# A change to a kernel

A Trainium2 kernel in raw Bass. Each change is traced through the code before it is run; then its result is given, and at the end why.

## The inputs

From the reference program:

~~~python
D_MODEL = 1024
BATCH = 1
SEQ = 256
DEPTH = 2
HEAD_DIM = 64
MIX_WIDTH = D_MODEL
N_HEADS_A = (MIX_WIDTH // 2) // (2 * HEAD_DIM)
DV_A = 2 * HEAD_DIM
N_HEADS_B = (MIX_WIDTH // 2) // HEAD_DIM
DILATED_PATTERNS = ((128, 1), (512, 4), (2048, 16))
N_HEADS_C = (MIX_WIDTH // 2) // HEAD_DIM
MOBA_BLOCK = 256
MOBA_TOPK = 3
MOBA_Q_CHUNK = 16
N_HEADS_D = (MIX_WIDTH // 2) // HEAD_DIM
FORGET_BIAS_INIT = 4.0
Q_BLOCK = 128
NUM_BUCKETS = 32
MAX_DISTANCE = 128
N_BIAS_HEADS = max(N_HEADS_A + N_HEADS_B, N_HEADS_C)
D_FF = -(-8 * D_MODEL // (3 * 256)) * 256
LN_EPS = 1e-5
DEEPNORM_ALPHA = (2 * DEPTH) ** 0.25
DEEPNORM_BETA = (8 * DEPTH) ** -0.25
ATTN_SCALE = HEAD_DIM ** -0.5
AB_SIZES = [N_HEADS_A * 2 * HEAD_DIM, N_HEADS_A * 2 * HEAD_DIM, N_HEADS_A * DV_A,
            N_HEADS_B * HEAD_DIM, N_HEADS_B * HEAD_DIM, N_HEADS_B * HEAD_DIM]
CD_SIZES = [N_HEADS_C * HEAD_DIM] * 3 + [N_HEADS_D * HEAD_DIM] * 3 + [N_HEADS_D]
IN_AB = sum(AB_SIZES)
NA_KH = 8
def setup_inputs(seed=0):
    out = dict(first_inputs(seed))
    for name, value in second_inputs(seed + 1).items():
        if name != "x":
            out[name + "_2"] = value
    return out
def setup_inputs(seed=0):
    import zlib
    import numpy as np
    out = dict(_drawn_inputs(seed))
    spreads = {}
    factors = {'b_ada': 3.955,
     'diff_subln_g': 8.0,
     'forget_b': 32.056,
     'b_ada_2': 2.797,
     'norm_g_2': 8.0,
     'qk_norm_g_2': 8.0,
     'na_rpb_2': 8.0,
     'wa_sink_2': 8.0}
    for name, (base, spread) in spreads.items():
        noise = np.random.default_rng([zlib.crc32(name.encode()), seed]).standard_normal(out[name].shape)
        drawn = base * np.exp(spread * noise) if base else spread * noise
        out[name] = jnp.asarray(drawn.astype(out[name].dtype))
    for name, factor in factors.items():
        out[name] = (out[name] * factor).astype(out[name].dtype)
    return out
~~~

## The kernel

This version passes the check below. Parts that the changes do not touch are left out, as marked.

~~~python
from contextlib import ExitStack
import numpy as np
import concourse.bass as bass
from concourse import mybir
F32 = mybir.dt.float32
F32R = mybir.dt.float32r
ALU = mybir.AluOpType
ACT = mybir.ActivationFunctionType
AX = mybir.AxisListType
P = 128
D = 1024
NT = D // P
T = 256
DFF = 2816
NF = DFF // P
DEPTH = 2
HD = 64
CW = 256
KC = 8
PIECE = 2
SPLIT = 4
# ... lines 22 to 31 left out
AK = KC * CW // AW
AG = KC // AK
# ... lines 34 to 49 left out
    for kv in range(2):
# ... lines 51 to 87 left out
    def __init__(self, sem, credit=0):
        self.sem, self.total, self.credit = sem, credit, credit
    def take(self, n):
        at = self.total
        self.total += n
        return at
class At:
    def __init__(self, reg, u, unroll, n):
        self.reg, self.u, self.unroll, self.n = reg, u, unroll, n
    def __call__(self, f):
        first = f(self.u)
        if self.reg is None:
            return first
        steps = [f(self.u + self.unroll * k) for k in range(self.n)]
        by = steps[1] - steps[0]
        assert all(b - a == by for a, b in zip(steps, steps[1:])), steps
        return self.reg * by + first if by else first
def each(eng, lo, hi, unroll, body, chain=None, links=0):
    for s in range(lo, hi):
        body(At(None, s, 1, 1))
class Chain:
    def __init__(self, eng, sem):
        self.eng, self.sem, self.k, self.reg, self.per = eng, sem, 0, None, 0
# ... lines 111 to 119 left out
    def wait(self, k):
        self.eng.wait_ge(self.sem, self.reg * self.per + k if self.reg is not None else k)
    def link(self, ins):
        self.wait(self.mark(ins))
class Chunk:
    def __init__(self, n, kind, weight, k0, kt, c0, cw, order):
        self.n, self.kind, self.weight = n, kind, weight
        self.k0, self.kt, self.c0, self.cw, self.order = k0, kt, c0, cw, order
        self.pieces = []
class Piece:
    def __init__(self, g, chunk, k0, kt):
        self.g, self.chunk, self.k0, self.kt = g, chunk, k0, kt
class Stage:
    def __init__(self, kind, *, ada=None, bias=None, bias_in=None, chunks=None, diff=None,
                 first=None, gain=None, gain_b=None, gate=None, groups=None, h_wait=None, half=None, hidden=None,
                 hi=None, host=None, items=None, koff=None, ktile=None, last_ln=None, layer=None, hosted=None,
# ... lines 136 to 142 stand in the diff
        self.hi, self.host, self.items, self.koff, self.ktile = hi, host, items, koff, ktile
        self.last_ln, self.layer, self.hosted, self.mm, self.n = last_ln, layer, hosted, mm, n
        self.name, self.nblk, self.need, self.normed, self.o_wait, self.out = name, nblk, need, normed, o_wait, out
        self.pairs, self.q_in, self.qoff, self.qtile, self.ready = pairs, q_in, qoff, qtile, ready
        self.rmm, self.ro, self.root, self.rows, self.sums, self.scale = rmm, ro, root, rows, sums, scale
# ... lines 148 to 154 stand in the diff
class Item:
    def __init__(self, what, chunk, grp, host, n):
        self.what, self.chunk, self.grp, self.host, self.n = what, chunk, grp, host, n
class Rows:
    def __init__(self, chunks, host, grp):
        self.chunks, self.host, self.grp = chunks, host, grp
class Half:
    def __init__(self, n, p, qt, nb, q, k, qoff, koff, vblk, vcol, vw, vrow, bias, sink, diff, out):
        self.n, self.p, self.qt, self.nb, self.q, self.k = n, p, qt, nb, q, k
        self.qoff, self.koff, self.vblk, self.vcol, self.vw, self.vrow = qoff, koff, vblk, vcol, vw, vrow
# ... lines 165 to 167 left out
class Step:
    def __init__(self, g, u, host, gg, ug):
        self.g, self.u, self.host, self.gg, self.ug = g, u, host, gg, ug
# ... lines 171 to 174 left out
def _build(nc, ctx, a, c, out):
# ... lines 176 to 180 left out
    HH = sb("H_hi", [P, NT, 2 * T], F32R)
    HL = sb("H_lo", [P, NT, 2 * T], F32R)
    RAWS = sb("raw_weights", [P, RAW, KC * CW])
    WH = sb("weight_hi", [P, SPLIT, PIECE * CW], F32R)
    WL = sb("weight_lo", [P, SPLIT, PIECE * CW], F32R)
# ... lines 186 to 222 left out
    AH = region("hidden_hi", [P, NF, 2 * T], F32R)
    AL = region("hidden_lo", [P, NF, 2 * T], F32R)
# ... lines 225 to 264 left out
    BANK = [ctx.enter_context(nc.psum_tensor(f"bank{b}", [P, 512], F32)) for b in range(8)]
    PAIR = [(BANK[0], BANK[1]), (BANK[2], BANK[3])]
# ... lines 267 to 273 left out
    lo_done = (sem("lo_done_even"), sem("lo_done_odd"))
# ... lines 275 to 295 left out
    qn_sq, qn_sums, qn_root = Tally(sem("qknorm_sq")), Tally(sem("qknorm_sums")), Tally(sem("qknorm_root"))
# ... lines 297 to 301 left out
    second = Tally(sem("second_map_scaled"))
# ... lines 303 to 309 left out
    CHUNKS, PIECES, GROUPS, ADA = [], [], [], []
# ... lines 311 to 314 left out
    def chunk(kind, w, k0, kt, c0, cw=CW, order=None):
        ch = Chunk(len(CHUNKS), kind, w, k0, kt, c0, cw, order)
# ... lines 317 to 332 left out
    ADA_CHUNKS = [24, 24, 36, 36]
    def vectors(ch):
        m, at = ch.order
        return 1 if m < 2 or (m == 3 and at * AW >= 5 * D) else 2
    def ada_chunk():
        m, k = ada_at["m"], ada_at["c"]
        ch = chunk("a", view(W["ada"][m]), AK * (k % AG), AK, AW * (k // AG), AW, order=(m, k // AG))
        ADA.append(ch)
        ada_at["c"] += 1
        if ada_at["c"] == ADA_CHUNKS[m]:
            ada_at.update(m=m + 1, c=0)
        return ch
    PLAN = []
# ... lines 346 to 362 left out
    def item_tiles(it):
        kind = it.what[0]
        return [12] if kind == "kv" else [(0 if kind == "q" else 8) + it.what[1] + j for j in range(2)] \
            if kind in "qk" else []
    def add(kind, **k):
        now = dict(h_wait=h_ready.total, o_wait=o_done.total, x=x_ready.total,
                   bias_in=bias_in.total, last_ln=False)
        PLAN.append(Stage(kind, **{**now, **k}))
        return PLAN[-1]
    def ada_run(n):
        add("ada", chunks=[ada_chunk() for _ in range(n)], hosted=len(ADA))
    def need(ada, last):
        n = sum(ADA_CHUNKS[:ada]) + D // CW * (last + 1)
        assert n <= len(ADA), (n, len(ADA))
        return n // AG
    def mod(kind, ada, shift, scale, n, gain=None, gain_b=None, last_ln=False):
        s = add(kind, ada=ada, shift=shift, scale=scale, n=n, gain=gain, gain_b=gain_b, last_ln=last_ln,
                need=None if last_ln else need(ada, max(shift, scale)))
        if kind != "mod":
# ... lines 382 to 384 left out
            if kind == "ln":
                s.mean, s.cen = mean_mm.take(1), centred.take(8)
        if kind == "ln":
            s.x_out = x_ready.take(1)
        if not last_ln:
            s.src = mod_src.take(8) if kind != "mod" else None
            s.hi, s.t2, s.h = (t.take(8) for t in (mod_hi, mod_t2, h_ready))
    def ffn(w_in, w_out, n, ada, gate, half, hosted, first):
# ... lines 393 to 400 stand in the diff
            ready=act_ready.take(11), host=host)
        groups = []
        for m in range(4):
            cs = [chunk("g", view(w_out), k, min(KC, NF - k), CW * m) for k in range(0, NF, KC)]
            groups.append(Rows(chunks=cs, host=ada_chunk() if steps[-1].host and m < 3 else None,
                               grp=group("dve")))
        add("proj", n=n, groups=groups, ada=ada, gate=gate, half=half, hidden=True, first=first,
            ready=act_ready.total, x_out=x_ready.take(1),
            need=need(ada, gate))
    def w_out(w, n, ada, gate, first, hosted):
        groups = [Rows(chunks=[chunk("g", view(w), 0, KC, CW * m)], host=ada_chunk() if m < hosted else None,
                       grp=group("dve")) for m in range(4)]
        all_hosted = len(ADA) if ada == 3 else None
        add("proj", hosted=all_hosted, n=n, groups=groups, ada=ada, gate=gate, half=False, hidden=False, first=first,
            ready=o_done.total, x_out=x_ready.take(1),
            need=need(ada, gate))
    def qkv(w, items, n, hosted, q_n, layer):
        st = add("qkv", n=n, items=[], ready=h_ready.total, first=n == T, layer=layer)
        for c0, what in items:
            if what[0] == "forget":
# ... lines 421 to 427 stand in the diff
        if layer >= 2:
            st.sq, st.sums, st.root, st.rstd = qn_sq.take(13), qn_sums.take(13), qn_root.take(4), qn_rstd.take(4)
            st.rows = {t: q_n if t < 8 else n for t in range(13)}
            st.mm, st.take = {}, {}
            for at in sorted(QK_AT):
                for what in QK_AT[at]:
                    if what[0] in ("spread", "rope", "dup"):
                        st.mm[what], st.take[what] = qn_mm.take(1), qn_read.take(1)
            st.bias_in = bias_in.total + 16 * 34
        st.hosted = len(ADA)
        state.update(q_in=st.done, normed=None, hosted=st.hosted)
    def heads(qtile, ktile, vcol, out, bias, sink=None, diff=False, nblk=lambda qt: 4, qoff=0, koff=0, vblk=0,
              vrow=640, vw=P):
        return [Half(n=0, p=p, qt=qt, nb=nblk(qt), q=qtile(p), k=ktile(p), qoff=qoff, koff=koff, vblk=vblk,
                     vcol=vcol(p), vw=vw, vrow=vrow, bias=bias and (lambda hh, p=p, qt=qt: bias(p, hh, qt)),
                     sink=None if sink is None else sink(p), diff=diff, out=out(p))
                for p in range(4) for qt in range(2)]
    def attention(halves, sub=None):
        s = add("attn", halves=halves, sub=sub, **state)
        s.bias_in = bias_in.total
        for n, h in enumerate(halves):
# ... lines 449 to 451 left out
            h.sk = sink_done.take(2) if h.sink is not None else None
            h.pb = probs.take(h.units)
            h.second = second.take(1) if h.diff else None
            h.pv = pv_done.take(1)
            h.o = o_done.take(1) if h.qt else o_done.total
        for n, h in enumerate(halves):
            h.tu, h.cp = turned.take(h.slots), copied.take(h.slots)
            if sub and n == sub[1]:
                s.sub_cp = copied.take(2)
        at = 0
        for h in halves:
            h.pt = at
            at += h.slots
    def causal_heads(q, k, vcol, out_tile, bias, diff=False):
# ... lines 466 to 486 left out
    qkv(a["w_in_cd"][0],
# ... lines 488 to 490 left out
    add("bias", what="t5", rows=(12, 8), take=bias_in.take(16 * 9))
    attention(causal_heads(0, 0, 0, 0, t5(lambda p, hh: 2 * p + hh))
              + causal_heads(4, 4, 512, 4, lambda p, hh, qt: CAUSAL[:, T - P * (qt + 1):T]))
    FORGET = PLAN[-1].halves[8:]
    w_out(a["w_o"][1], T, 1, 2, True, 3)
    mod("ln", 1, 3, 4, T, gain=16, gain_b=48)
    ffn(a["w_ffn_in"][1], a["w_ffn_out"][1], T, 1, 5, False, True, True)
    mod("ln", 1, 0, 0, T, gain=24, gain_b=56, last_ln=True)
    for l in range(DEPTH):
        last = l == DEPTH - 1
        n = 2 * T
        mod("rms", 2 + l, 0, 1, n, gain=64 + 24 * l)
        ffn(a["w_ffn_up_2"][l, 0], a["w_ffn_down_2"][l, 0], n, 2 + l, 2, True, True, False)
        mod("rms", 2 + l, 3, 4, n, gain=64 + 24 * l + 8)
        qkv(a["w_in_2"][l],
            [(1024, ("k", 0)), (2048, ("kv",)), (1280, ("k", 2)), (512, ("q", 4)), (768, ("q", 6)), (0, ("q", 0)),
             (256, ("q", 2)), (1536, ("v", 0)), (1792, ("v", 256))], n, 2 if last else 5, T if last else n, 2 + l)
        add("bias", what="na", layer=l, take=bias_in.take(16 * 34))
        state["normed"] = qn_read.total
        halves = heads(lambda p: p, lambda p: p, lambda p: P * p, lambda p: p,
                       lambda p, hh, qt: BT[:, 512 * (2 * p + hh) + T * qt:512 * (2 * p + hh) + T * qt + T])
        halves += heads(lambda p: 4 + p, lambda p: 5 + p // 2, lambda p: 512 + HD * (p // 2), lambda p: 4 + p,
                        lambda p, hh, qt: WINDOW[:, qt, :], sink=lambda p: 8 * l + 2 * p, vw=HD)
        if not last:
            one = dict(nblk=lambda qt: 2, qoff=T, koff=T, vblk=2, bias=None)
            halves += heads(lambda p: p, lambda p: p, lambda p: P * p, lambda p: p, **one)
            halves += heads(lambda p: 4 + p, lambda p: 5 + p // 2, lambda p: 512 + HD * (p // 2), lambda p: 4 + p,
                            sink=lambda p: 8 * l + 2 * p, vw=HD, **one)
        attention(halves)
        n2 = T if last else 2 * T
        w_out(a["w_out_2"][l], n2, 2 + l, 5, False, 4)
        mod("rms", 2 + l, 6, 7, n2, gain=64 + 24 * l + 16)
# ... lines 523 to 528 stand in the diff
        eng.wait_ge(landed[f(at.u).n % RAW], at(lambda s: 16 * (f(s).n // RAW + 1)))
    def wait_split(eng, at, f):
        eng.wait_ge(lo_done[f(at.u).g % 2], at(lambda s: f(s).g // 2 + 1))
    def split_low(eng, at, f):
        p = f(at.u)
        ch = p.chunk
# ... lines 535 to 539 left out
    def ahead(at, f, split, late):
        p = f(at.u)
        if p.g + SPLIT >= len(PIECES):
            return
        if PIECES[p.g + SPLIT].chunk.n - p.chunk.n > RAW:
            late.append(p.g + SPLIT)
        else:
            split(at, lambda s: PIECES[f(s).g + SPLIT])
    def wait_slot(eng, at, f):
        if f(at.u).n < RAW:
            return
        before = lambda s: CHUNKS[f(s).n - RAW]
        if before(at.u).kind == "g":
            wait_split(eng, at, lambda s: before(s).pieces[-2])
            if at.reg is not None:
                eng.sem_inc(sp_waited, 1)
            wait_split(eng, at, lambda s: before(s).pieces[-1])
        else:
            eng.wait_ge(ada_used, at(lambda s: before(s).raw_order + 1))
        if at.reg is not None:
            eng.sem_inc(sp_waited, 1)
    def unroll(s):
        return 4 if s.host else 2
# ... lines 563 to 568 left out
    def _(sp):
        def load(at, f):
            ch = f(at.u)
            wait_slot(sp, at, f)
            src = ch.weight[:, ch.k0:ch.k0 + ch.kt, bass.ds(at(lambda s: f(s).c0), ch.cw)]
            sp.dma_start(raw_ap(ch.n, ch.kt, ch.cw), src).then_inc(landed[ch.n % RAW], 16)
        def load_one(ch):
            load(At(None, 0, 1, 1), lambda s: ch)
# ... lines 577 to 585 stand in the diff
            step(At(None, 10, 1, 1))
        def bias(s, part, parts):
            if part == 0:
                sp.wait_ge(skew_out, 48)
                sp.wait_ge(region_free, 1)
                sp.wait_ge(h_ready.sem, s.h_wait)
                if s.what == "na":
                    sp.wait_ge(na_out, 16)
            if s.what == "t5":
# ... lines 595 to 600 left out
            else:
                tiles, row = [], NA_ROWS * NA_WIDTH
                for q in range(4):
                    half, qt = q % 2, q // 2
                    for h in range(NA_H):
                        src = bass.AP(na_dram.tensor, (s.layer * NA_H + h) * row + (3 - q) * NA_WIDTH + 63,
# ... lines 607 to 609 left out
                if part == 0:
# ... lines 611 to 614 left out
            for dst, src in tiles[len(tiles) * part // parts:len(tiles) * (part + 1) // parts]:
                sp.dma_start(dst, src).then_inc(bias_in.sem, 16)
        for s, after in zip(PLAN, PLAN[1:] + [None]):
            if s.kind == "ada":
# ... lines 619 to 641 left out
    def _(pool):
# ... lines 643 to 680 left out
        def ffn_in(s):
            def step(at):
                t = at(lambda k: 2 * k)
                pool.wait_ge(act_hi.sem, at(lambda k: s.hi + k + 1))
                pool.tensor_tensor(AL[:, bass.ds(t, 2), 0:s.n], T2[:, :, 0:s.n],
                                   AH[:, bass.ds(t, 2), 0:s.n].bitcast(F32), ALU.subtract
                                   ).then_inc(act_ready.sem, 1)
            each(pool, 0, 10, unroll(s), step)
            step(At(None, 10, 1, 1))
        for s in PLAN:
# ... lines 691 to 701 left out
            elif s.kind == "attn":
                if s.sub:
# ... lines 704 to 707 left out
    def _(pe):
        closed, one = {"at": 0}, At(None, 0, 1, 1)
        def mm(o, w, x, start, stop):
            return pe.matmul(o, w, x, start=start, stop=stop, skip_group_check=True)
        def product(o, kt, wh, wl, xh, xl, start, stop):
            mm(o, wh, xh, start, False)
            mm(o, wh, xl, False, False)
            return mm(o, wl, xh, False, stop)
        def ada(at, f):
            close(f(at.u).raw_order)
# ... lines 718 to 721 left out
        def sum_rows(g):
            nv = vectors(ADA[AG * g])
# ... lines 724 to 728 left out
                    ins = mm(B_ADA[:, j * nv + v:j * nv + v + 1],
                             ACC[:, g % 2, v, j * P:(j + 1) * P], ones[:, 0:1], True, True)
            ins.then_inc(ada_sum, 1)
        def wait_bank(at, f):
            g = f(at.u)
# ... lines 734 to 742 stand in the diff
                for k in range(pc.kt):
                    kk = k_base + pc.k0 + k
                    if ready:
                        ready(kk)
                    for j in range(width):
                        ins = product(PAIR[grp.n % 2][j][:, 0:n], kk, wh[:, k, j * P:(j + 1) * P],
                                      wl[:, k, j * P:(j + 1) * P], xh[:, kk, 0:n], xl[:, kk, 0:n],
                                      kk == 0, kk == kt_all - 1)
                    if left:
                        ins = left(wh, wl, k, kk)
                ins.then_inc(piece_used.sem, 1)
                if hook:
                    hook(i)
        def tokens(ch, grp, n, col, cw, bank_of, at_col):
            def part(wh, wl, k, kk):
                for tt in range(n // P):
                    o = bank_of(tt)[:, at_col(tt):at_col(tt) + cw]
                    first = kk == 0 and at_col(tt) == 0
                    h, lo = HH[:, kk, tt * P:(tt + 1) * P], HL[:, kk, tt * P:(tt + 1) * P]
                    mm(o, h, wh[:, k, col:col + cw], first, False)
                    mm(o, h, wl[:, k, col:col + cw], False, False)
                    ins = mm(o, lo, wh[:, k, col:col + cw], False, kk == KC - 1)
                return ins
            return part
        def modulated(last):
            return lambda kk: pe.wait_ge(h_ready.sem, last - NT + kk + 1)
        def qk_norm(s, i, j):
            for what in QK_AT.get((i, j), ()):
                kind, t = what
                if kind == "sums":
                    if t:
                        pe.wait_ge(qn_root.sem, s.root + t)
                    for k, tile in enumerate(ROUNDS[t]):
                        pe.wait_ge(qn_sq.sem, s.sq + ROUND_END[t] - len(ROUNDS[t]) + k + 1)
# ... lines 777 to 779 left out
                elif kind in ("spread", "rope", "dup"):
                    pe.wait_ge(qn_read.sem, s.take[what] - 1)
                    o = B_T[s.take[what] % 2]
                    if kind == "spread":
                        (r, k), w = place(t), s.rows[t]
                        pe.wait_ge(spread_in, 16 * 5 * (s.layer - 1))
# ... lines 786 to 788 left out
                    elif kind == "rope":
                        pe.wait_ge(qn_read.sem, s.take["spread", t] + 1)
                        ins = mm(o[:, 0:T], rotate[:, :], qk_tile(t)[:, 0:T], True, True)
                    else:
                        pe.wait_ge(qn_read.sem, s.take["rope", 12] + 1)
                        ins = mm(o[:, :], dup[t][:, :], KB[:, 4, :], True, True)
                    ins.then_inc(qn_mm.sem, 1)
# ... lines 796 to 802 stand in the diff
                    for k in range(KC):
                        ins = product(B_STAT[0:8, 0:T], k, FH[:, k, :], FL[:, k, :], HH[:, k, 0:T], HL[:, k, 0:T],
# ... lines 805 to 833 stand in the diff
        def proj(s, norm):
            xh, xl, kt = (AH, AL, NF) if s.hidden else (HH, HL, NT)
            if not s.hidden:
                pe.wait_ge(o_done.sem, s.ready)
            def hidden(kk):
                if kk % 2 == 0:
                    pe.wait_ge(act_ready.sem, s.ready - NF // 2 + kk // 2 + 1)
            def two(at):
                for b in range(2):
                    grp = lambda k: s.groups[2 * k + b]
                    wait_bank(at, lambda k: grp(k).grp)
                    for j in range(len(grp(0).chunks)):
                        features(at, lambda k: grp(k).chunks[j], grp(at.u).grp, kt, KC * j, xh, xl, s.n,
                                 ready=hidden if s.hidden and at.u == 0 and b == 0 else None)
                    if grp(at.u).host:
                        ada(at, lambda k: grp(k).host)
                    if b or at.u:
                        sums(norm, 2 * at.u + b - 1, s.groups[2 * at.u + b - 1].grp.done)
            for k in range(2):
                two(At(None, k, 1, 1))
            if s.hosted:
                close(s.hosted)
        def setup():
# ... lines 857 to 866 left out
            for i, b in enumerate(TURN_BANKS):
# ... lines 868 to 902 left out
        def attn(s):
# ... lines 904 to 961 left out
            pe.wait_ge(ada_out, s.hosted // AG)
# ... lines 963 to 981 left out
        for before, s, after in zip([None] + PLAN, PLAN, PLAN[1:] + [None]):
# ... lines 983 to 1001 left out
    def _(act):
        chain = Chain(act, act_chain)
        late = list(range(SPLIT))
        one = At(None, 0, 1, 1)
        def split(at, f):
            p = f(at.u)
            ch = p.chunk
            wait_landed(act, at, lambda s: f(s).chunk)
# ... lines 1010 to 1055 left out
        def squares(s, m, done):
            if s.kind == "rms":
# ... lines 1058 to 1060 left out
        def stats(s, before):
            act.wait_ge(x_ready.sem, s.x)
            for t in range(6 if s.kind == "rms" and before.kind == "proj" else 0, NT):
                if s.kind == "ln":
# ... lines 1065 to 1067 left out
            bank, eps = (B_T[0], EPS[:, 0:1]) if s.kind == "ln" else (B_STAT, EPS[:, 1:2])
            act.activation(RB[:, 0:s.n], bank[:, 0:s.n], ACT.Sqrt, bias=eps, scale=1.0 / D).then_inc(rstd_sq.sem, 1)
        def modulate(s):
            act.wait_ge(ada_out, s.need)
            ad = AD[s.ada]
            def tile(at):
                par, t = at.u % 2, at(lambda k: k)
                if s.kind != "mod":
                    act.wait_ge(mod_src.sem, at(lambda k: s.src + k + 1))
                wait_apart(act, h_ready.sem, at(lambda k: s.h + k - 1), act_waited)
                for v in range(s.n // T):
                    cols = slice(v * T, v * T + T)
                    src = T1[:, par, cols] if s.kind == "rms" else \
                        X[:, bass.ds(t, 1), cols].rearrange("p o n -> p (o n)")
                    sc = GS[:, bass.ds(t, 1), v] if s.kind == "rms" else ad[:, bass.ds(at(lambda k: 8 * s.scale + k), 1), v]
# ... lines 1083 to 1088 stand in the diff
            for j, t in enumerate(item_tiles(it)):
                (r, k), w = place(t), s.rows[t]
                if r:
                    act.wait_ge(qn_sums.sem, s.sums + ROUND_END[r - 1])
                act.activation(SQUARES[k][:, 0:w], pair[j][:, 0:w], ACT.Square).then_inc(qn_sq.sem, 1)
        def qk_roots(s, i, j):
# ... lines 1095 to 1100 left out
                    act.activation(RB[rows, :], B_STAT[rows, :], ACT.Sqrt, bias=EPS[rows, 1:2], scale=1.0 / HD
                                   ).then_inc(qn_root.sem, 1)
        def qkv(s):
            if s.layer == 0:
                act.wait_ge(skew_out, 48)
            for i, it in enumerate(s.items):
# ... lines 1107 to 1113 stand in the diff
                used(one, lambda _: it.chunk.pieces[-1])
                pair, kind, n = PAIR[it.grp.n % 2], it.what[0], it.n
                if kind in "qk":
                    dst, t = (QB if kind == "q" else KB), it.what[1]
                    for j in range(2):
                        ins = act.activation(dst[:, t + j, 0:n], pair[j][:, 0:n], ACT.Copy,
                                             scale=-SCALE if s.first and kind == "q" else 1.0)
                elif kind == "v":
                    row = D if s.first else 640
                    v = VB[:, 0:n // P * row].rearrange("p (b n) -> p b n", n=row)
                    for j in range(n // T):
                        ins = act.activation(v[:, 2 * j:2 * j + 2, it.what[1]:it.what[1] + CW],
                                             pair[j][:, :].rearrange("p (b n) -> p b n", b=2), ACT.Copy)
                else:
                    v = VB[:, :].rearrange("p (b n) -> p b n", n=640)
                    act.activation(KB[:, 4, :], pair[0][:, :], ACT.Copy)
                    ins = act.activation(v[:, :, 512:640], pair[1][:, :].rearrange("p (b n) -> p b n", b=4),
                                         ACT.Copy)
                if s.layer >= 2:
                    qk_squares(s, it)
                ins.then_inc(ev_act.sem, 1)
        def ffn_in(s):
            n = s.n
            def hidden_hi(at):
                t = at(lambda k: 2 * k)
                wait_apart(act, act32.sem, at(lambda k: s.a32 + k + 1), act_waited)
# ... lines 1140 to 1146 stand in the diff
                act.activation(T1[:, 0, 0:n], PAIR[gg.n % 2][0][:, 0:n], ACT.Silu)
# ... lines 1148 to 1154 stand in the diff
            step(At(None, 10, 1, 1))
        def proj(s, norm):
            for m, g in enumerate(s.groups):
                for ch in g.chunks:
                    for p in ch.pieces:
                        ahead(one, lambda _: p, split, late)
                    if m and ch is g.chunks[0]:
                        squares(norm, m - 1, s.groups[m - 1].grp.done)
# ... lines 1163 to 1168 left out
        def attn(s):
            hs = s.halves
            def exp(h):
                first = 2 * (h.n % 2)
                act.wait_ge(nmax.sem, h.mx + 1)
                if h.sink is not None:
# ... lines 1175 to 1178 left out
                for hh in range(2) if h.sink is not None else ():
                    act.activation(ES[:, first + hh:first + hh + 1], SINK[:, h.sink + hh:h.sink + hh + 1], ACT.Exp,
                                   bias=NM[:, first + hh:first + hh + 1]).then_inc(sink_done.sem, 1)
                for hh in range(2):
                    j, nk = first + hh, P * h.nb
# ... lines 1184 to 1219 left out
        for before, s, after in zip([None] + PLAN, PLAN, PLAN[1:] + [None]):
# ... lines 1221 to 1242 left out
    def _(dve):
        chain = Chain(dve, dve_chain)
        late = list(range(SPLIT))
        closed = {"read": 0, "acc": [0, 0]}
        one = At(None, 0, 1, 1)
        def split(at, f):
            split_low(dve, at, f)
        def flush():
            while late:
                g = late.pop(0)
                split(one, lambda _: PIECES[g])
        def used(at, f):
            dve.wait_ge(piece_used.sem, at(lambda s: f(s).g + SPLIT + 1))
        def ada(at, f, part=0, parts=1):
            ch = f(at.u)
            g, first = ch.raw_order // AG, ch.raw_order % AG * AK
            if part == 0:
                if first and g > closed["read"]:
                    close(ch.raw_order)
                wait_landed(dve, at, f)
                if first == 0 and g >= 2:
                    dve.wait_ge(ada_sum, g - 1)
            w, nv = raw_ap(ch.n, AK, AW), vectors(ch)
            for k in range(AK * part // parts, AK * (part + 1) // parts):
                for v in range(nv):
                    acc = ACC[:, g % 2, v, :]
                    i = first + k if ch.order[0] < 2 else 8 + 2 * (first + k) + v
                    if first + k == 0:
                        ins = dve.tensor_scalar(acc, w[:, k, :], SILU_C[:, i:i + 1], None, ALU.mult)
                    else:
                        chain.wait(closed["acc"][v])
                        ins = dve.scalar_tensor_tensor(out=acc, in0=w[:, k, :], scalar=SILU_C[:, i:i + 1], in1=acc,
                                                       op0=ALU.mult, op1=ALU.add)
                    closed["acc"][v] = chain.mark(ins)
# ... lines 1277 to 1282 stand in the diff
                ahead(at, lambda k: f(k).pieces[i], split, late)
                if host:
                    ada(at, host, i, n)
                if hook:
                    hook(i)
# ... lines 1288 to 1291 left out
        def columns(g):
            m, at = ADA[AG * g].order
            nv, n = vectors(ADA[AG * g]), AW // P
# ... lines 1295 to 1345 left out
        def norm(s):
            n, ad = s.n, AD[s.ada]
            rms = s.kind == "rms"
# ... lines 1349 to 1352 left out
            if s.kind == "ln":
# ... lines 1354 to 1358 left out
            if s.kind != "mod":
                dve.wait_ge(rstd_sq.sem, s.rstd + 1)
                chain.link(dve.reciprocal(RB[:, 0:n], RB[:, 0:n]))
            linked = s.kind == "ln"
            def tile(at):
                par, t = at.u % 2, at(lambda k: k)
                x = flat(X[:, bass.ds(t, 1), 0:n])
                if s.kind != "mod":
# ... lines 1367 to 1369 left out
                    if rms:
# ... lines 1371 to 1379 left out
                    dve.wait_ge(mod_src.sem, at(lambda k: s.src + k + 1))
                for v in range(n // T):
                    cols = slice(v * T, v * T + T)
                    src = T1[:, par, cols] if rms else flat(X[:, bass.ds(t, 1), cols])
                    sc = GS[:, bass.ds(t, 1), v] if rms else ad[:, bass.ds(at(lambda k: 8 * s.scale + k), 1), v]
# ... lines 1385 to 1398 stand in the diff
                pair = PAIR[s.steps[at.u].ug.n % 2]
                for j in range(2):
                    ins = dve.tensor_tensor(T2[:, j, 0:n], T1[:, j, 0:n], pair[j][:, 0:n], ALU.mult)
                ins.then_inc(act32.sem, 1)
                dve.wait_ge(act32.sem, at(lambda k: s.a32 + k + 1))
                dve.sem_inc(ev_dve.sem, 1)
            each(dve, 0, 11, 2, step)
            if s.hosted:
                close(s.hosted)
        def proj(s):
            n, ad = s.n, AD[s.ada]
            dve.wait_ge(ada_out, s.need)
            for m, g in enumerate(s.groups):
                for ch in g.chunks:
                    ahead_of(one, lambda _: ch, (lambda _: g.host) if g.host and ch is g.chunks[-1] else None)
                used(one, lambda _: g.chunks[-1].pieces[-1])
                pair = PAIR[g.grp.n % 2]
# ... lines 1416 to 1418 left out
                if s.first:
                    for j in range(2):
                        t = 2 * m + j
                        ins = dve.tensor_scalar(T2[:, j, 0:n], pair[j][:, 0:n], ad[:, 8 * s.gate + t, :], None, ALU.mult)
# ... lines 1423 to 1425 left out
                else:
                    for j in range(2):
                        t = 2 * m + j
                        for v in range(n // T):
                            cols = slice(v * T, v * T + T)
                            gate = GS[:, t, v:v + 1] if s.half else ad[:, 8 * s.gate + t, v:v + 1]
                            ins = dve.scalar_tensor_tensor(out=X[:, t, cols], in0=pair[j][:, cols], scalar=gate,
                                                           in1=X[:, t, cols], op0=ALU.mult, op1=ALU.add)
                chain.link(ins)
                dve.sem_inc(g.grp.tally.sem, 1)
# ... lines 1436 to 1461 left out
        def qk_norm(s, i, j):
            for what in QK_AT.get((i, j), ()):
# ... lines 1464 to 1474 left out
                elif kind != "sums":
                    o = B_T[s.take[what] % 2]
                    dve.wait_ge(qn_mm.sem, s.mm[what] + 1)
# ... lines 1478 to 1490 left out
        def attn(s):
            dve.wait_ge(bias_in.sem, s.bias_in)
            hs = s.halves
            def maxima(h):
                first, nk = 2 * (h.n % 2), P * h.nb
# ... lines 1496 to 1520 left out
            def row_scale(h):
                both = slice(2 * (h.n % 2), 2 * (h.n % 2) + 2)
# ... lines 1523 to 1527 left out
                first, nk = 2 * (h.n % 2), P * h.nb
                if h.diff:
                    p1 = PR[:, first + 1, 0:nk]
                    dve.tensor_scalar(p1, p1, RI[:, first + 1:first + 2], LAM[:, 4:5], ALU.mult, ALU.mult
                                      ).then_inc(second.sem, 1)
# ... lines 1533 to 1537 left out
            def join(h):
                first, nk = 2 * (h.n % 2), P * h.nb
                dve.wait_ge(second.sem, h.second + 1)
                dve.scalar_tensor_tensor(out=PR[:, first, 0:nk], in0=PR[:, first, 0:nk], scalar=RI[:, first:first + 1],
                                         in1=PR[:, first + 1, 0:nk], op0=ALU.mult, op1=ALU.add).then_inc(probs.sem, 1)
            def take(h, pair):
# ... lines 1544 to 1547 left out
                else:
                    hi, lo = HH[:, h.out, h.qoff:h.qoff + T], HL[:, h.out, h.qoff:h.qoff + T]
# ... lines 1550 to 1553 left out
            for i, h in enumerate(hs):
# ... lines 1555 to 1561 left out
                if s.sub and i == s.sub[2]:
                    sub_norm()
            take(hs[-1], (len(hs) - 1) // 2)
        for s in PLAN:
            if s.kind == "setup":
                setup()
            elif s.kind == "ada":
                for ch in s.chunks:
                    ada(one, lambda _, ch=ch: ch)
                    if ch is s.chunks[3]:
                        lambdas()
                close(s.hosted)
                flush()
            elif s.kind in ("mod", "ln", "rms"):
                if s.need:
                    dve.wait_ge(ada_out, s.need)
                norm(s)
            elif s.kind == "qkv":
                for i, it in enumerate(s.items):
# ... lines 1581 to 1586 stand in the diff
                    close(s.hosted)
            elif s.kind == "ffn_in":
                ffn_in(s)
            elif s.kind == "proj":
                proj(s)
            elif s.kind == "attn":
                attn(s)
            elif s.kind == "finish":
# ... lines 1595 to 1600 left out
def kernel(**inputs):
# ... lines 1602 to 1609 left out
    for name, v in shape_constants().items():
# ... lines 1611 to 1617 left out
~~~

## The check

Each version is built for the chip and then run in the instruction-level simulator with its race detector on. The run must end, and the outputs must be finite and agree with the reference within bounds. A version can fail by a data race, a semaphore race, a deadlock, NaN or inf, wrong values, a read of memory that it has not written, or a refusal by the build. The simulator fills memory that was never written with NaN and refuses most reads of bytes that still belong to an earlier tile.

## Change 1, to the kernel above

~~~diff
--- before.py
+++ after.py
@@ -136,7 +136,7 @@
                  mm=None, n=None, name=None, nblk=None, need=None, normed=None, o_wait=None, out=None, pairs=None,
                  q_in=None, qoff=None, qtile=None, ready=None, rmm=None, ro=None, root=None, rows=None, sums=None, scale=None,
                  shift=None, silu=None, sink=None, sq=None, steps=None, take=None, unroll=None, vblk=None,
-                 vcol=None, vrow=None, vw=None, what=None, x=None, x_out=None, a32=None, halves=None, sub=None):
+                 vcol=None, vrow=None, vw=None, what=None, lead=None, x=None, x_out=None, a32=None, halves=None, sub=None):
         self.kind, self.ada, self.bias, self.bias_in = kind, ada, bias, bias_in
         self.chunks, self.diff, self.first, self.gain, self.gain_b = chunks, diff, first, gain, gain_b
         self.gate, self.groups, self.h_wait, self.half, self.hidden = gate, groups, h_wait, half, hidden
@@ -148,7 +148,7 @@
         self.shift, self.silu, self.sink, self.sq, self.steps = shift, silu, sink, sq, steps
         self.take, self.unroll, self.vblk, self.vcol, self.vrow = take, unroll, vblk, vcol, vrow
         self.vw, self.what, self.x, self.x_out, self.a32 = vw, what, x, x_out, a32
-        self.halves, self.sub = halves, sub
+        self.halves, self.sub, self.lead = halves, sub, lead
 class Group:
     def __init__(self, n, tally, done):
         self.n, self.tally, self.done = n, tally, done
@@ -393,8 +393,9 @@
         steps, host = [], hosted
         for s in range(NF // 2):
             g = chunk("g", view(w_in), 0, KC, CW * s)
-            a1 = ada_chunk() if host and len(ADA) < sum(ADA_CHUNKS) else None
+            a1 = ada_chunk() if s and host and len(ADA) < sum(ADA_CHUNKS) else None
             u = chunk("g", view(w_in), 0, KC, DFF + CW * s)
+            a1 = ada_chunk() if s == 0 and host and len(ADA) < sum(ADA_CHUNKS) else a1
             steps.append(Step(g=g, u=u, host=a1, gg=group("act"), ug=group("dve")))
         done = len(ADA) if steps[-1].host is None and host else None
         add("ffn_in", hosted=done, n=n, steps=steps, silu=silu_g.take(11), a32=act32.take(11), hi=act_hi.take(11),
@@ -421,7 +422,7 @@
                 st.items.append(Item(what=what, chunk=None, grp=None, host=None, n=n))
             else:
                 ch = chunk("g", view(w), 0, KC, c0)
-                host = ada_chunk() if len(st.items) < hosted else None
+                host = ada_chunk() if 0 < len(st.items) <= hosted else None
                 st.items.append(Item(what=what, chunk=ch, grp=group("act"), host=host,
                                      n=q_n if what[0] == "q" else n))
         st.done = ev_act.total
@@ -523,6 +524,17 @@
         ffn(a["w_ffn_up_2"][l, 1], a["w_ffn_down_2"][l, 1], n2, 2 + l, 8, True, True, False)
     add("finish")
     assert len(ADA) == sum(ADA_CHUNKS), len(ADA)
+    for s, after in zip(PLAN, PLAN[1:]):
+        if after.kind in ("ffn_in", "qkv") and s.kind in ("mod", "ln", "rms"):
+            s.lead = (after.steps[0].g, after.steps[0].u) if after.kind == "ffn_in" else \
+                (after.items[0].chunk, after.items[1].chunk)
+            at = s.lead[0].pieces[0].g
+            PIECES[at:at + 8] = [c.pieces[i] for i in range(4) for c in s.lead]
+    for k, p in enumerate(PIECES):
+        p.g = k
+    def lead_split(s, t, split_next):
+        if s.lead and t >= 3 and t < 7:
+            split_next(s.lead[t % 2 ^ 1].pieces[(t - 3) // 2])
     def raw_ap(n, kt, cw):
         return RAWS[:, n % RAW, 0:kt * cw].rearrange("p (t n) -> p t n", t=kt)
     def wait_landed(eng, at, f):
@@ -577,9 +589,12 @@
         def ffn_in(s):
             def step(at):
                 load(at, lambda k: s.steps[k].g)
+                if at.u == 0:
+                    load(at, lambda k: s.steps[k].u)
                 if s.steps[at.u].host:
                     load(at, lambda k: s.steps[k].host)
-                load(at, lambda k: s.steps[k].u)
+                if at.u:
+                    load(at, lambda k: s.steps[k].u)
             step(At(None, 0, 1, 1))
             step(At(None, 1, 1, 1))
             each(sp, 2, 10, unroll(s), step)
@@ -734,9 +749,11 @@
             if g.n >= 2:
                 before = lambda s: GROUPS[f(s).n - 2]
                 pe.wait_ge(before(at.u).tally.sem, at(lambda s: before(s).done))
-        def features(at, f, grp, kt_all, k_base, xh, xl, n, width=2, left=None, ready=None, hook=None):
+        def features(at, f, grp, kt_all, k_base, xh, xl, n, width=2, left=None, ready=None, hook=None, only=None):
             ch = f(at.u)
             for i, pc in enumerate(ch.pieces):
+                if only is not None and i != only:
+                    continue
                 wait_split(pe, at, lambda s: f(s).pieces[i])
                 wh = WH[:, pc.g % SPLIT, :].rearrange("p (t n) -> p t n", n=CW)
                 wl = WL[:, pc.g % SPLIT, :].rearrange("p (t n) -> p t n", n=CW)
@@ -796,7 +813,6 @@
         def qkv(s):
             for i, it in enumerate(s.items):
                 ch, grp = it.chunk, it.grp
-                ready = modulated(s.ready) if it is s.items[0] else None
                 hook = (lambda j: qk_norm(s, i, j)) if s.layer >= 2 else None
                 if it.what[0] == "forget":
                     pe.wait_ge(fg_lo, 1)
@@ -805,29 +821,49 @@
                                       k == 0, k == KC - 1)
                     ins.then_inc(fg_mm, 1)
                     continue
+                pair = PAIR[grp.n % 2]
+                if i < 2:
+                    wait_bank(one, lambda _: grp)
+                    if i == 0:
+                        continue
+                    both = s.items[0:2]
+                    for k in range(KC // PIECE):
+                        for m, b in enumerate(both):
+                            part = tokens(b.chunk, b.grp, s.n, P, P, lambda tt: PAIR[b.grp.n % 2][1], lambda tt: P * tt) \
+                                if b.what[0] == "kv" else None
+                            features(one, lambda _: b.chunk, b.grp, KC, 0, HH, HL, b.n, 1 if part else 2, part,
+                                     ready=modulated(s.ready) if m == 0 else None, only=k)
+                    if it.host:
+                        ada(one, lambda _: it.host)
+                    continue
                 wait_bank(one, lambda _: grp)
-                pair = PAIR[grp.n % 2]
                 if it.what[0] == "v":
                     part = tokens(ch, grp, s.n, 0, CW, lambda tt: pair[tt // 2], lambda tt: CW * (tt % 2))
                     features(one, lambda _: ch, grp, KC, 0, HH, HL, s.n, 0, part, hook=hook)
-                elif it.what[0] == "kv":
-                    part = tokens(ch, grp, s.n, P, P, lambda tt: pair[1], lambda tt: P * tt)
-                    features(one, lambda _: ch, grp, KC, 0, HH, HL, s.n, 1, part, ready=ready, hook=hook)
                 else:
-                    features(one, lambda _: ch, grp, KC, 0, HH, HL, it.n, ready=ready, hook=hook)
+                    features(one, lambda _: ch, grp, KC, 0, HH, HL, it.n, hook=hook)
                 if it.host:
                     ada(one, lambda _: it.host)
             if s.hosted:
                 close(s.hosted)
         def ffn_in(s):
-            def step(at, ready=None):
+            def first(at, ready):
+                st = s.steps[at.u]
                 wait_bank(at, lambda k: s.steps[k].gg)
-                features(at, lambda k: s.steps[k].g, s.steps[at.u].gg, KC, 0, HH, HL, s.n, ready=ready)
+                wait_bank(at, lambda k: s.steps[k].ug)
+                for k in range(KC // PIECE):
+                    features(at, lambda k: s.steps[k].g, st.gg, KC, 0, HH, HL, s.n, ready=ready, only=k)
+                    features(at, lambda k: s.steps[k].u, st.ug, KC, 0, HH, HL, s.n, only=k)
+                if st.host:
+                    ada(at, lambda k: s.steps[k].host)
+            def step(at):
+                wait_bank(at, lambda k: s.steps[k].gg)
+                features(at, lambda k: s.steps[k].g, s.steps[at.u].gg, KC, 0, HH, HL, s.n)
                 if s.steps[at.u].host:
                     ada(at, lambda k: s.steps[k].host)
                 wait_bank(at, lambda k: s.steps[k].ug)
                 features(at, lambda k: s.steps[k].u, s.steps[at.u].ug, KC, 0, HH, HL, s.n)
-            step(At(None, 0, 1, 1), modulated(s.h_wait))
+            first(At(None, 0, 1, 1), modulated(s.h_wait))
             each(pe, 1, 11, unroll(s), step)
             if s.hosted:
                 close(s.hosted)
@@ -1083,6 +1119,7 @@
                     sh = ad[:, bass.ds(at(lambda k: 8 * s.shift + k), 1), v]
                     ins = act.activation(T2[:, par, cols], src, ACT.Identity, bias=sh, scale=sc)
                 ins.then_inc(mod_t2.sem, 1)
+                lead_split(s, t, lambda p: ahead(one, lambda _: p, split, late))
             each(act, 0, 8, 2, tile)
         def qk_squares(s, it):
             pair = PAIR[it.grp.n % 2]
@@ -1107,7 +1144,10 @@
                 if it.what[0] == "forget":
                     forget_logs()
                     continue
-                for j, p in enumerate(it.chunk.pieces):
+                if i == 0:
+                    for p in [b.chunk.pieces[j] for j in (2, 3) for b in s.items[0:2]]:
+                        ahead(one, lambda _: p, split, late)
+                for j, p in enumerate(it.chunk.pieces) if i > 1 else ():
                     ahead(one, lambda _: p, split, late)
                     if s.layer >= 2:
                         qk_roots(s, i, j)
@@ -1140,7 +1180,11 @@
                 act.activation(AH[:, bass.ds(t, 2), 0:n], T2[:, :, 0:n], ACT.Copy).then_inc(act_hi.sem, 1)
             def step(at):
                 gg = s.steps[at.u].gg
-                for i in range(KC // PIECE):
+                if at.u == 0:
+                    for i in (2, 3):
+                        ahead(at, lambda k: s.steps[k].g.pieces[i], split, late)
+                        ahead(at, lambda k: s.steps[k].u.pieces[i], split, late)
+                for i in range(KC // PIECE) if at.u else ():
                     ahead(at, lambda k: s.steps[k].g.pieces[i], split, late)
                 used(at, lambda k: s.steps[k].g.pieces[-1])
                 act.wait_ge(act32.sem, at(lambda k: s.a32 + k))
@@ -1148,7 +1192,7 @@
                 act.activation(T1[:, 1, 0:n], PAIR[gg.n % 2][1][:, 0:n], ACT.Silu).then_inc(silu_g.sem, 1)
                 act.wait_ge(silu_g.sem, at(lambda k: s.silu + k + 1))
                 act.sem_inc(ev_act.sem, 1)
-                for i in range(KC // PIECE):
+                for i in range(KC // PIECE) if at.u else ():
                     ahead(at, lambda k: s.steps[k].u.pieces[i], split, late)
                 hidden_hi(at)
             each(act, 0, 10, unroll(s), step)
@@ -1277,6 +1321,12 @@
             if part == parts - 1:
                 chain.wait(closed["acc"][nv - 1])
                 dve.sem_inc(ada_used, 1)
+        def lead_rest(first, second, host):
+            for i in (2, 3):
+                for ch in (first, second):
+                    ahead(one, lambda _: ch.pieces[i], split, late)
+                    if host:
+                        ada(one, lambda _: host, 2 * i - 4 + (ch is second), 4)
         def ahead_of(at, f, host=None, hook=None):
             n = len(f(at.u).pieces)
             for i in range(n):
@@ -1385,14 +1435,18 @@
                     sh = ad[:, bass.ds(at(lambda k: 8 * s.shift + k), 1), v]
                     ins = dve.tensor_scalar(flat(HH[:, bass.ds(t, 1), cols]), src, sc, sh, ALU.mult, ALU.add)
                 ins.then_inc(mod_hi.sem, 1)
+                lead_split(s, t, lambda p: ahead(one, lambda _: p, split, late))
             each(dve, 0, 8, 2, tile, chain if linked else None, 2)
             if s.kind == "ln":
                 dve.drain().then_inc(x_ready.sem, 1)
         def ffn_in(s):
             n = s.n
             def step(at):
-                ahead_of(at, lambda k: s.steps[k].g, (lambda k: s.steps[k].host) if s.steps[at.u].host else None)
-                ahead_of(at, lambda k: s.steps[k].u)
+                if at.u == 0:
+                    lead_rest(s.steps[0].g, s.steps[0].u, s.steps[0].host)
+                else:
+                    ahead_of(at, lambda k: s.steps[k].g, (lambda k: s.steps[k].host) if s.steps[at.u].host else None)
+                    ahead_of(at, lambda k: s.steps[k].u)
                 used(at, lambda k: s.steps[k].u.pieces[-1])
                 dve.wait_ge(silu_g.sem, at(lambda k: s.silu + k + 1))
                 dve.wait_ge(act_ready.sem, at(lambda k: s.ready + k))
@@ -1581,6 +1635,10 @@
                     if it.what[0] == "forget":
                         forget_cum()
                         continue
+                    if i == 1:
+                        lead_rest(s.items[0].chunk, it.chunk, it.host)
+                    if i < 2:
+                        continue
                     ahead_of(one, lambda _: it.chunk, (lambda _: it.host) if it.host else None,
                              (lambda j: qk_norm(s, i, j)) if s.layer >= 2 else None)
                 if s.hosted:
~~~

### Trace

1. Hunks in order.
- `Stage` gains the field `lead`.
- `ffn` plan: for step 0 the ada chunk is created after `u`; `CHUNKS` order g, u, host; RAWS slots `n % RAW`.
- `qkv` plan: hosts move from items 0..hosted-1 to items 1..hosted.
- After `add("finish")`: the first two chunks after each mod/ln/rms stage are interleaved in `PIECES`, `p.g` renumbered, `lead_split` added; WH/WL slots `g % 4`, `lo_done`, `piece_used`.
- SP `ffn_in`: step 0 loads g, u, host; `landed`, `wait_slot`.
- PE `features`: `only`.
- PE `qkv`: items 0 and 1 interleaved over both PAIRs, `hook` not passed, kv branch moved.
- PE `ffn_in`: `first`, both PAIRs.
- ACT `modulate`, `qkv`, `ffn_in`: `ahead` calls moved.
- DVE `lead_rest`, `norm`, `ffn_in`, `qkv`: the same, plus ada parts; ACC, `ada_used`.

2. Renumbering. KC/PIECE = 4 pieces a chunk. With `at` = G, chunk A gets G, G+2, G+4, G+6 and chunk B gets G+1, G+3, G+5, G+7. Are A and B adjacent in `PIECES`? Item 0 has no host (`0 < len`) and step 0 creates its host after `u`, so no chunk stands between them. Group creation order is unchanged. The slice holds exactly their eight pieces.

3. Split sequence on ACT and DVE. `ahead` on piece g splits g+4. The previous stage's last four `ahead` calls split G..G+3. `lead_split`: t=3 gives `lead[0].pieces[0]` = G, t=4 `lead[1].pieces[0]` = G+1, t=5 G+2, t=6 G+3; these split G+4..G+7. The following stage calls A2, B2, A3, B3 = G+4..G+7, splitting G+8..G+11. Every piece is split once, in rising g. PE consumes A0, B0, A1, B1, ... = G..G+7, so `piece_used` and `lo_done[g % 2] >= g // 2 + 1` still count in order.

4. Does `lead_split` block the modulation it sits in? The wait inside `split` is left out; by `used` (`g + SPLIT + 1`), slot reuse for G+4 needs PE done with G. Piece G (kk 0, 1) needs `h_ready` for tiles 0 and 1, issued before the t=3 split. G+1 needs the same tiles. G+2 (kk 2, 3) needs tile 3, and its dependent split stands at t=5. G+3 likewise, at t=6. No cycle through `h_ready`. PE's `wait_bank` on both groups depends on groups n-2, evacuated in earlier stages.

5. `wait_slot` on SP. It waits `wait_split` on `pieces[-2]` and `pieces[-1]` of the chunk RAW earlier. For A these are G+4 and G+6, one parity. Are G and G+2 covered? They have the same parity, and `lo_done` reaching (G+6)//2+1 counts all earlier ones of that parity. B is symmetric on the other semaphore. The slot's readers are all counted.

6. RAW slots. B must land before G+1 is split, during the previous proj's last chunk L (n = A.n−1). B.n = L.n+2, and with RAW below this difference `late` catches the piece. RAW's value is left out. `ahead`'s test `> RAW` sees differences of at most 2 or 3 here. The step-0 host H (n = A.n+2) is read by DVE in `lead_rest` after the split of G+8, which belongs to chunk A.n+3. With RAW = 3 that chunk takes A's slot, freed at t=5's split, and H takes L's. SP loads in `CHUNKS` order, so neither waits on DVE's later work.

7. Ada parts. `2 * i - 4 + (ch is second)` gives 0, 1, 2, 3 of 4, so the last part still increments `ada_used`. Host counts: qkv keeps its number of hosts provided item `hosted` is not "forget"; the first-model item lists are left out. For the second model, hosts sit on items 1..5 or 1..2. `assert len(ADA)` holds on the printed lines.

8. PSUM. A and B use PAIR[n % 2] and PAIR[(n+1) % 2], four distinct banks, so interleaved `start` flags clear only their own bank, which is the zero region given in the Trainium skill, "PSUM — Partial Sum Buffer". For the kv item (index 1), `tokens` writes `PAIR[b.grp.n % 2][1]` with `first` only at `at_col == 0`; the lambdas are consumed within the iteration that binds `b`. HH is read for B after A's `ready` wait on the same kk. ACT reads A's pair after `used(G+6)`, and PE writes G+7 into the other pair. In `ffn_in` ACT's Silu follows the same wait. No bank is shared.

9. Dropped hooks. For i < 2 PE passes no `hook`, ACT skips `qk_roots`, and DVE's `lead_rest` has none. Does `QK_AT` hold work at (0, j) or (1, j)? Its definition is left out. The printed lines bound it. Item 0 has no squares before ACT evacuates it, which follows PE's last piece of item 0. Item 0 squares tiles 8 and 9, item 1 tile 12, item 2 tiles 10 and 11. `qn_sq.take(13)` over `qn_root.take(4)` makes four rounds, and "sums" for round 0 waits for each of its tiles' squares. In the old order, the earliest place for it is during item 1 if round 0 were tiles 8, 9 only, and item 2 if it includes tile 12. Thirteen tiles in four rounds, written in the order 8, 9, 12, 10, 11, 4.., cannot be fixed from the printed lines. If an entry stood at (1, j), `qn_sums` would never reach its count and ACT's `act.wait_ge(qn_sums.sem, s.sums + ROUND_END[r - 1])` would hang. No printed line shows such an entry, so this stays open and unproved.

10. Neighbours of the added splits. ACT's split now follows the T2 activation; it writes WH, not T2. DVE's `split_low` follows the HH `tensor_scalar` and writes WL. Neither reads the tile just written. In the "ln" stage the `dve.drain()` still follows the loop. The `last_ln` stage is followed by "rms", so `lead` is None there. `t` is a plain int, since `each` passes `At(None, ...)`.

11. First stage. `late = list(range(SPLIT))` is flushed on DVE after the ada run, splitting pieces 0..3 = A0, B0, A1, B1. B must land by then: its slot waits on `ada_used` of an ada chunk, which DVE has already counted. SP's load order for that stage is left out; the ACT flush point is also left out.

12. SP bias loads and the order of `load_one` in qkv are left out. `CHUNKS` order for items is A, B, host, item 2, matching a chunk-then-host walk.

13. Weighing. No printed line yields a certain fault. The riskiest new access is the WH/WL slot rewritten from inside the modulation loop at t=3..6; `PIECES[at:at + 8] = ...` with `s.lead[t % 2 ^ 1].pieces[(t - 3) // 2]` keeps splits in g order, and each depends only on tiles already modulated. The open risks are a deadlock from a `QK_AT` entry at item 1 or from RAW, both on lines left out. The forecast is a pass.

Verdict before the run: it passes the check (chance of passing: 66 in 100).

### Result

The version failed with a data race.

~~~text
PsumBankConflict: PSUM bank conflict (core 0): PE WRITE(bank0) and the earlier Activation READ(bank0) both use PSUM bank 0, partitions 0-31, and nothing orders them: the earlier instruction is Activation instruction #928 and engine PE is only synchronized with Activation instructions through #927.
Prior Instruction I-21057 : ACT Activation out=[dt.float32@tmp1_set:[[1024, 128], [1, 512]]] in=[dt.float32@bank0_set:[[512, 128], [1, 512]], 0, 1, 0] func=ActivationFunctionType.Square  update:S[qknorm_sq]++1
Current Instruction I-9931 :  PE Matmult wait:S[lo_done_even]>=267 out=[dt.float32@bank0_set:[[512, 128], [1, 512]]] in=[dt.float32r@H_hi_set:[[4096, 128], [1, 512]], dt.float32r@weight_hi_set:[[2048, 128], [1, 128]]] start_tensor_calc=True stop_tensor_calc=False tile_size=(128, 128) tile_position=(0, 0) 
~~~

## Trying a fix

The message sets PE's write of bank0 against ACT's earlier `Square`, #928, which increments `qknorm_sq`; PE is ordered only through #927. In ACT's `qkv`, `ins` is still the second `Copy` when `ins.then_inc(ev_act.sem, 1)` runs, so `wait_bank` does not cover `qk_squares`. Formerly item 2's pieces were split while ACT walked item 1, after item 0's squares, so `lo_done` ordered them. The new `if i == 0` loop splits G+8..G+11, all of item 2, before item 0 is evacuated; `lo_done_even` >= 267 is even piece 532. Item 2 reuses item 0's pair. A repair must order PE's item 2 behind both squares; a PE wait does so while keeping the early splits. Item 3's splits still follow item 1's square; `ffn_in` has no squares.

~~~diff
--- before.py
+++ after.py
@@ -838,4 +838,6 @@
                     continue
                 wait_bank(one, lambda _: grp)
+                if i == 2 and s.layer >= 2:
+                    pe.wait_ge(qn_sq.sem, s.sq + len(item_tiles(s.items[0])))
                 if it.what[0] == "v":
                     part = tokens(ch, grp, s.n, 0, CW, lambda tt: pair[tt // 2], lambda tt: CW * (tt % 2))
~~~

Item 0 is ("k", 0), so `item_tiles` gives two tiles and PE waits for `s.sq + 2`, which counts the squares of both banks of the pair. Later squares come from ACT after the counted ones, so they do not race with the wait. ACT reaches item 0's squares with items 0 and 1 alone finished on PE, likely without a `qn_sums` wait. What remains is a dropped `QK_AT` hook at item 1 or another hidden fault. Chance of passing: 82 in 100.

The patched version passed the check.

The run confirms that waiting for `s.sq + 2` removes the reported race and that no other check fails in the simulator; the patched version was not run on a chip. It cures the fault and keeps the early splits, giving up only the overlap of item 2's matmuls with item 0's Squares. Calling `qk_squares` before the Copies is another place, untested. That `lo_done` carried the former order rests on left-out split lines.

## Why change 1 failed

The rule is in the Trainium skill, "PSUM — Partial Sum Buffer": accesses of two engines to one bank and quadrant need a semaphore between them. In the lines printed, nothing but the place of ACT's splits, likely through `wait_split`, stood before the change between the Squares and the next matmul into their banks. A chip can be harmed: where the accesses overlap, that page gives a collision error and wrong reads, and the matmul can overwrite values being squared.

The trace in hindsight. Step 8 closed with "No bank is shared" after checking only the two interleaved chunks, A and B, against each other. No step visited item 2's reuse of item 0's pair. Step 3 had the fact, "splitting G+8..G+11", but checked only the order of g, not where those splits now stand among ACT's PSUM reads. Step 13's open risks, two deadlocks, left this race out.

Step 9's suspected hang from dropped hooks was not the fault: the patched version drops them too and its run ends. Step 6's "B.n = L.n+2" is false after `w_out(..., False, 4)`, where a host chunk follows L and B.n = L.n+3.

To carry over. When splits or prefetches move earlier in an engine's stream, list each PSUM bank's last reader and check that some wait before the next matmul into that bank counts an increment by that reader or by work ordered after it, not only one by an earlier instruction. A wait on the moved work may have been the only order.
